# A change to a kernel

A Trainium2 kernel in raw Bass. Each change is traced through the code before it is run; then its result is given, and at the end why.

## The inputs

From the reference program:

~~~python
D_MODEL = 1024
BATCH = 1
SEQ = 1024
DEPTH = 1
DEC_BATCH = 8
DEC_SEQ = 1
PAST_LEN = 8192
PAGE_SIZE = 128
MIX_WIDTH = D_MODEL
HGRN_WIDTH = MIX_WIDTH // 2
HGRN_HEADS = 4
HGRN_DK = HGRN_WIDTH // HGRN_HEADS
HGRN_DV = HGRN_WIDTH // HGRN_HEADS
HGRN_CHUNK = 64
POOL_WIDTH = MIX_WIDTH - HGRN_WIDTH
POOL_WINDOWS = (2, 4, 8, 16)
POOL_GROUPS = len(POOL_WINDOWS)
POOL_GROUP_DIM = POOL_WIDTH // POOL_GROUPS
POOL_STATE = max(POOL_WINDOWS) - 1
IN_PROJ = 4 * HGRN_WIDTH + POOL_WIDTH
MEM_LEN = 256
X_HEADS = 4
X_HEAD_DIM = D_MODEL // X_HEADS
D_FF = -(-8 * D_MODEL // (3 * 256)) * 256
EPS = 1e-6
kernel_name = "hgrn2_pool_hybrid_decode_step"
_drawn_inputs = setup_inputs
def setup_inputs(seed: int = 0) -> dict:
    key = jax.random.key(seed)
    ks = jax.random.split(key, 24)
    f32 = jnp.float32
    nrm = lambda k, s, sc: jax.random.normal(k, s, f32) * sc
    gain = lambda k, s: 1.0 + 0.02 * jax.random.normal(k, s, f32)
    return {
        "x_prompt": nrm(ks[0], (BATCH, SEQ, D_MODEL), 1.0),
        "x_sample": nrm(ks[1], (DEC_BATCH, DEC_SEQ, D_MODEL), 1.0),
        "mem_prompt": nrm(ks[2], (BATCH, MEM_LEN, D_MODEL), 1.0),
        "state_hgrn": nrm(ks[3], (DEPTH, DEC_BATCH, HGRN_HEADS, HGRN_DK, HGRN_DV), 0.3),
        "state_pool": nrm(ks[4], (DEPTH, DEC_BATCH, POOL_STATE, POOL_WIDTH), 1.0),
        "cache_mem_k": nrm(ks[5], (DEPTH, DEC_BATCH, MEM_LEN, X_HEADS, X_HEAD_DIM), 1.0),
        "cache_mem_v": nrm(ks[6], (DEPTH, DEC_BATCH, MEM_LEN, X_HEADS, X_HEAD_DIM), 1.0),
        "g_mix": gain(ks[7], (DEPTH, D_MODEL)),
        "w_in": nrm(ks[8], (DEPTH, D_MODEL, IN_PROJ), D_MODEL ** -0.5),
        "hgrn_lb": nrm(ks[9], (DEPTH + 1, HGRN_WIDTH), 0.1),
        "hgrn_norm": gain(ks[10], (DEPTH, HGRN_WIDTH)),
        "pool_mix": nrm(ks[11], (DEPTH, POOL_GROUPS, POOL_GROUP_DIM, POOL_GROUP_DIM), POOL_GROUP_DIM ** -0.5),
        "pool_scale": gain(ks[12], (DEPTH, POOL_WIDTH)),
        "w_out": nrm(ks[13], (DEPTH, MIX_WIDTH, D_MODEL), MIX_WIDTH ** -0.5),
        "g_mem": gain(ks[14], (DEPTH, D_MODEL)),
        "w_mem_kv": nrm(ks[15], (DEPTH, D_MODEL, 2 * D_MODEL), D_MODEL ** -0.5),
        "g_cross": gain(ks[16], (DEPTH, D_MODEL)),
        "w_cq": nrm(ks[17], (DEPTH, D_MODEL, D_MODEL), D_MODEL ** -0.5),
        "w_co": nrm(ks[18], (DEPTH, D_MODEL, D_MODEL), D_MODEL ** -0.5),
        "g_ffn": gain(ks[19], (DEPTH, D_MODEL)),
        "w_ffn_in": nrm(ks[20], (DEPTH, D_MODEL, 2 * D_FF), D_MODEL ** -0.5),
        "w_ffn_out": nrm(ks[21], (DEPTH, D_FF, D_MODEL), D_FF ** -0.5),
        "g_final": gain(ks[22], (D_MODEL,)),
    }
def setup_inputs(seed=0):
    import zlib
    import numpy as np
    out = dict(_drawn_inputs(seed))
    spreads = {}
    factors = {'hgrn_norm': 8.0,
     'pool_scale': 5.286,
     'g_mem': 2.876,
     'g_cross': 8.0,
     'g_ffn': 4.561,
     'g_final': 2.816}
    for name, (base, spread) in spreads.items():
        noise = np.random.default_rng([zlib.crc32(name.encode()), seed]).standard_normal(out[name].shape)
        drawn = base * np.exp(spread * noise) if base else spread * noise
        out[name] = __import__('jax').numpy.asarray(drawn.astype(out[name].dtype))
    for name, factor in factors.items():
        out[name] = (out[name] * factor).astype(out[name].dtype)
    return out
~~~

## The kernel

This version passes the check below. Parts that the changes do not touch are left out, as marked.

~~~python
from contextlib import ExitStack
import numpy as np
import concourse.bass as bass
from concourse import mybir
from concourse.alu_op_type import AluOpType as ALU
ACT = mybir.ActivationFunctionType
F32 = mybir.dt.float32
F32R = mybir.dt.float32r
I32 = mybir.dt.int32
AX_X = mybir.AxisListType.X
P = 128
D = 1024
KB = D // P
TP = 1024
NS = 8
T = TP + NS
CH = 344
NC = T // CH
H = 4
W = 512
C = 64
MID = (C - 1) // 2
PAIRS = TP // (2 * C)
POOLW = (2, 4, 8, 16)
PAST = 15
M = 256
XD = 256
# ... lines 28 to 32 left out
SCALE = XD ** -0.5
# ... lines 34 to 37 left out
def make_phases():
    ph = [Phase("qfi", 12, NC, 0), Phase("gu", 8, NC, 0), Phase("out", 8, NC, None), Phase("cq", 8, NC, 1),
# ... lines 40 to 42 left out
    n, done, scaled = 0, 4, 0
    for p in ph:
        p.first, p.done, p.scaled = n, done, scaled
# ... lines 46 to 49 left out
def hybrid_layer(nc, t, stop=None):
    t = {name: ap[0] if name in PER_LAYER else ap for name, ap in t.items()}
    phases = make_phases()
    ph = {p.name: p for p in phases}
    after = {a.name: b for a, b in zip(phases, phases[1:])}
    with ExitStack() as ctx:
        def sem(name):
            return ctx.enter_context(nc.semaphore(name))
        base = 16512
        spot = [base]
        def put(name, shape, dt=F32, at=None):
            free = int(np.prod(shape[1:])) * 4
            off = spot[0] if at is None else at
            if at is None:
                spot[0] += (free + 31) // 32 * 32
            assert off + free <= 229344, (name, off + free)
            return nc.alloc_sbuf_tensor_at(name, list(shape), dt, offset=off)
# ... lines 67 to 71 left out
        ident = put("ident", [P, P])
# ... lines 73 to 75 left out
        keep = put("keep", [P, W])
        rb = put("rb", [P, T])
# ... lines 78 to 86 left out
        pad = put("pad", [P, 4])
# ... lines 88 to 90 left out
        Z = T * 4
# ... lines 92 to 118 left out
        r2 = r0 + 16 * Z
# ... lines 120 to 122 left out
        qT = put("qT", [P, KB, T], at=r0)
        o_lo = put("o_lo", [P, KB, T], F32R, at=r0)
        o_hi = put("o_hi", [P, KB, T], F32R, at=r0 + 8 * Z)
        g2 = r0 + 8 * Z
# ... lines 127 to 130 left out
        mjunk = put("mjunk", [P, D], at=g2 + 28672)
        knat = put("knat", [P, 2, D], at=g2 + 16384)
        kvT = put("kvT", [P, 16, M], at=r2)
        vnat = put("vnat", [P, 2, D], at=r2 + 16384)
        rbm = put("rbm", [P, M], at=r2 + 24576 + 12288)
        qs = put("qs", [P, KB, P], at=r2 + 24576)
        pr = put("pr", [P, H, XD], at=r2 + 24576 + 4096)
        prT = put("prT", [P, KB, P], at=r2 + 24576 + 8192)
        smax = put("smax", [P, H], at=r2 + 24576 + 13312)
# ... lines 140 to 151 stand in the diff
        r3 = r0 + 24 * Z
        fa = put("fa", [P, T], at=r3)
        fp = put("fp", [P, 2, CH], at=r3 + Z)
        gfin = put("gfin", [P, D], at=r0)
        ytok = [put(f"ytok{n}", [P, D], at=r0 + 4096 * (n + 1)) for n in range(2)]
        yjunk = put("yjunk", [P, D], at=r0 + 4096 * 3)
        xt = [put(f"xt{n}", [P, D], at=r0 + n * 4096) for n in range(9)]
        junk = put("junk", [P, D], at=r0 + 9 * 4096)
        pm = ctx.enter_context(nc.psum_tensor("pm", [P, 8, 512], F32))
        bank = [pm[:, b, :] for b in range(8)]
        def wide(b0, n=2):
            return pm[:, b0:b0 + n, :].rearrange("p b c -> p (b c)")
# ... lines 164 to 167 left out
        mm_done = sem("mm_done")
        evac = sem("evac")
        const_in = sem("const_in")
        gmix_in = sem("gmix_in")
        setup = sem("setup")
# ... lines 173 to 193 left out
        turned = sem("turned")
        kv_out = sem("kv_out")
        ap_done = sem("ap_done")
# ... lines 197 to 199 left out
        o_done = sem("o_done")
        o_out = sem("o_out")
        stored = sem("stored")
# ... lines 203 to 234 left out
        mem_sq = sem("mem_sq")
        mem_turned = sem("mem_turned")
        mem_step = sem("mem_step")
# ... lines 238 to 243 left out
        sc_done = sem("sc_done")
# ... lines 245 to 250 left out
        pt_out = sem("pt_out")
        pv_done = sem("pv_done")
        pv_hi = sem("pv_hi")
# ... lines 254 to 262 stand in the diff
        sp_turned = sem("sp_turned")
        so_made = sem("so_made")
        silu_made = sem("silu_made")
# ... lines 266 to 301 left out
        def _(sp):
            def load_stripe(p, i, s, wait=True):
# ... lines 304 to 307 left out
                src = v[:, :, bass.ds(i * step + (off + extra), P)]
                sp.dma_start(raw[:, s, 0:kb, :], src).then_inc(raw_in[s], 16)
            for n in range(9):
                src = t["x_prompt"][0, n * P:(n + 1) * P, :] if n < 8 else t["x_sample"].rearrange("b o d -> (b o) d")
# ... lines 312 to 330 left out
            for p in live:
# ... lines 332 to 338 left out
                if p.name == "out":
                    sp.wait_ge(o_done, PAIRS + 2)
                    sp.wait_ge(S0_made, PAIRS + 1)
                    sp.dma_start(t["hgrn_prompt"][0].rearrange("h k v -> k h v"), hg["S0"][:, :, :]).then_inc(stored, 16)
                    sp.dma_start(past[0:NS * PAST, :],
                                 t["state_pool"].rearrange("b r c -> (b r) c")).then_inc(past_in, 16)
                    sp.dma_start(pmix[:, :, :], t["pool_mix"].rearrange("g c d -> c g d")).then_inc(misc_in, 16)
                    for b in range(NS):
                        if b >= 2:
                            sp.wait_ge(new_made, 2 * b - 2)
                        sp.dma_start(s_old[b % 2][:, :, :],
                                     t["state_hgrn"][b].rearrange("h k v -> k h v")).then_inc(old_in[b % 2], 16)
                if p.name == "cq":
# ... lines 352 to 388 stand in the diff
                rows = P if n < 8 else NS
                sp.wait_ge(y_made, n + 1)
                dst = t["y_prompt"][0, n * P:(n + 1) * P, :] if n < 8 else t["y_sample"].rearrange("b o d -> (b o) d")
# ... lines 392 to 397 left out
            sp.wait_ge(stored, 16 * 5)
# ... lines 399 to 405 left out
        def pairs(eng, p, body):
            n = p.stripes // 2
            with eng.Fori(0, n - 1) as i:
                body(i, False)
            body(n - 1, True)
        @block.gpsimd
        def _(pool):
            pool.memset(ident[:, :], 0.0).then_inc(setup, 1)
            pool.wait_ge(setup, 1)
            pool.affine_select(out=ident[:, :], in_=ident[:, :], compare_op=ALU.not_equal, fill=1.0, base=0,
                               pattern=[[-1, P]], channel_multiplier=1).then_inc(setup, 1)
            pool.memset(ones[:, :], 1.0).then_inc(setup, 1)
            pool.memset(cmaskf[:, :], 1.0).then_inc(setup, 1)
            pool.wait_ge(setup, 4)
            pool.affine_select(out=cmaskf[:, :], in_=cmaskf[:, :], compare_op=ALU.is_ge, fill=0.0, base=0,
                               pattern=[[1, P]], channel_multiplier=-1).then_inc(setup, 1)
            pool.wait_ge(setup, 5)
            pool.memset(cmaskf[0:C, C:P], 0.0).then_inc(setup, 1)
            pool.wait_ge(setup, 6)
            pool.tensor_copy(cmask[:, :], cmaskf[:, :]).then_inc(setup, 1)
            pool.memset(keep[:, :], 1.0).then_inc(setup, 1)
            pool.wait_ge(setup, 8)
            pool.memset(keep[:, :].rearrange("p (n c) -> p n c", c=C)[:, :, 0:1], 0.0).then_inc(setup, 1)
            pool.memset(eps[:, :], EPS).then_inc(setup, 1)
            pool.memset(pad[:, :], 0.0).then_inc(sq_made, 2)
            def gain_stripe(p, i, s):
                pool.wait_ge(raw_in[s], p.first * 8 + 16 * i + 16)
                g = gains[:, p.gain, :].unsqueeze(2).to_broadcast([P, KB, P])
                pool.tensor_tensor(raw[:, s, :, :], raw[:, s, :, :], g, ALU.mult).then_inc(gain_on, 1)
            def v_copy(i, s):
                p_ = 2 * i + s
                pool.wait_ge(evac, ph["gu"].done)
                pool.wait_ge(turned, p_ + 1)
                pool.tensor_copy(hg["iv"][:, :, :], i_[:, :, bass.ds(p_ * P, P)]).then_inc(iv_made, 1)
            def pooling():
# ... lines 441 to 445 left out
                pool.wait_ge(evac, ph["out"].done)
                pool.wait_ge(o_done, PAIRS + 2)
                pool.wait_ge(u_turned, 1)
                for g, w in enumerate(POOLW):
                    cur = u_[:, g, 0:TP]
                    for l in range(g + 1):
                        dst, sh = (pa, pb)[l % 2][:, :], 1 << l
                        step(pool.tensor_tensor(dst[:, sh:TP], cur[:, sh:TP], cur[:, 0:TP - sh], ALU.add))
                        step(pool.tensor_copy(dst[:, 0:sh], cur[:, 0:sh]))
                        cur = dst
                    for c in range(w - 1):
                        step(pool.tensor_scalar(cur[:, c:c + 1], cur[:, c:c + 1], w / (c + 1.0), None, ALU.mult))
# ... lines 458 to 463 stand in the diff
                slot = (3 * s + c) % 2
                pool.wait_ge(xsum, at + e + 1)
                pool.wait_ge(setup, 10)
                pool.tensor_tensor(xsq[:, slot, :], xnew[:, slot, :], xnew[:, slot, :], ALU.mult).then_inc(sq_made, 1)
                pool.wait_ge(sq_made, at + e + 3)
                cc = sqacc[:, c * CH:(c + 1) * CH]
                pool.tensor_tensor(cc, cc, xsq[:, slot, :], ALU.add).then_inc(sq_added, 1)
                pool.wait_ge(sq_added, at + e + 1)
            for p in live:
                if p.name == "out":
                    pooling()
                if p.name in ("out", "co"):
                    pool.wait_ge(evac, p.done + 1)
                    pool.memset(sqacc[:, :], 0.0).then_inc(pool_zero, 1)
                    pool.wait_ge(pool_zero, 1 if p.name == "out" else 2)
                    def body(i, last):
                        if last:
                            gain_stripe(after[p.name], 0, 0)
                        for s in range(2):
# ... lines 483 to 488 stand in the diff
                    pool.wait_ge(gmix_in, 16)
                ahead = p.name in ("cq", "in0")
                if ahead:
                    gain_stripe(p, 0, 1)
                with pool.Fori(1 if ahead else 0, p.stripes // 2) as i:
# ... lines 494 to 498 left out
        def _(act):
            def split_hi(p, i, s, free):
# ... lines 501 to 503 left out
                if free is not None:
                    act.wait_ge(mm_done, free)
                act.activation(w_hi[s][:, :, :], raw[:, s, :, :], ACT.Copy).then_inc(hi_made, 1)
            def split_next(p, i, s, last):
                n = nxt(p, i, s, last)
                if n:
                    split_hi(*n, free=p.done + 2 * p.chunks * i + s * p.chunks)
            split_hi(phases[0], 0, 0, None)
            act.wait_ge(chain, 1)
            act.wait_ge(setup, 10)
# ... lines 514 to 578 left out
            def mixer_end():
# ... lines 580 to 610 left out
                for g in range(H):
                    for c in range(NC):
# ... lines 613 to 615 left out
                        act.activation(y_hi[:, 4 + g, c * CH:(c + 1) * CH], bank[3 + e % 3][:, 0:CH], ACT.Copy,
                                       scale=pscale[:, g:g + 1]).then_inc(yb_hi, 1)
            def norm_factors(n):
# ... lines 619 to 621 left out
                act.wait_ge(evac, ph["cq"].done if n == 1 else ph["in0"].done)
                act.activation(r3_, pm[:, 3:6, 0:CH], ACT.Ln, scale=1.0 / D, bias=eps[:, 0:1]).then_inc(rb_made, 1)
                act.wait_ge(rb_made, 2 * n)
                act.activation(r3_, r3_, ACT.Exp, scale=-0.5).then_inc(rb_made, 1)
            def split_only(p):
                def body(i, last):
                    for s in range(2):
                        split_next(p, i, s, last)
                pairs(act, p, body)
            def memory_in():
                for n in range(2):
                    act.wait_ge(mem_in, 32)
                    if n:
                        act.wait_ge(mem_sq, n)
                    act.activation(mjunk[:, :], mtok[:, n, :], ACT.Square,
                                   accum_out=ss[:, 9 + n:10 + n]).then_inc(mem_sq, 1)
                act.wait_ge(mem_sq, 2)
                act.activation(rtok[:, 9:11], ss[:, 9:11], ACT.Ln, scale=1.0 / D, bias=eps[:, 0:1]).then_inc(mem_sq, 1)
                act.wait_ge(mem_sq, 3)
                act.activation(rtok[:, 9:11], rtok[:, 9:11], ACT.Exp, scale=-0.5).then_inc(mem_sq, 1)
            def q_block(n):
                if not isinstance(n, int) or n:
                    act.wait_ge(sc_done, n)
                act.wait_ge(evac, ph["kv"].done)
                act.activation(qs[:, :, :], qT[:, :, bass.ds(n * P, P)], ACT.Copy).then_inc(qs_made, 1)
            def exps(n):
                act.wait_ge(mx_made, n + 1)
                if not isinstance(n, int) or n:
                    act.wait_ge(pt_done, n)
                for h in range(H):
# ... lines 652 to 659 stand in the diff
                        q_block(n + 1)
                    act.wait_ge(pt_done, n + 1)
                    act.wait_ge(pv_done, n + 1)
                    act.activation(prT[:, :, :], wide(2).rearrange("p (k c) -> p k c", k=KB), ACT.Copy).then_inc(pt_out, 1)
                    if more:
                        exps(n + 1)
                with act.Fori(0, PAIRS - 1) as n:
                    body(n, True)
# ... lines 668 to 674 stand in the diff
                    mixer_end()
                    split_only(p)
                    norm_factors(1)
                elif p.name == "cq":
# ... lines 679 to 687 stand in the diff
                elif p.name.startswith("in"):
                    g0 = int(p.name[2:])
                    def body(i, last):
                        split_next(p, i, 0, last)
                        for c in range(NC):
                            act.wait_ge(evac, p.done + 6 * i + c + 1)
                            cc = fa[:, c * CH:(c + 1) * CH]
                            act.activation(cc, cc, ACT.Silu).then_inc(silu_made, 1)
                            if c == 1:
                                split_next(p, i, 1, last)
# ... lines 698 to 700 left out
            if stop is None:
                for n in range(9):
# ... lines 703 to 712 left out
                    act.activation(fac[0:rows, n:n + 1], fac[0:rows, n:n + 1], ACT.Exp, scale=-0.5).then_inc(yfac, 1)
        @block.vector
        def _(dve):
            dve.memset(ss[:, :], 1.0).then_inc(chain, 1)
            dve.memset(fac[:, 1:16], 0.0).then_inc(evac, 4)
            dve.memset(rtok[:, :], 0.0).then_inc(o_out, 1)
            dve.memset(fac[:, 0:1], 0.0).then_inc(pv_out, 1)
# ... lines 720 to 724 left out
            for n in range(9):
                cols = P if n < 8 else NS
                dve.wait_ge(x_turned, n + 1)
                src = wide(3 + 2 * (n % 2)).rearrange("p (k c) -> p k c", k=KB)[:, :, 0:cols]
# ... lines 729 to 773 left out
            def weigh(i, s):
                n = 2 * i + s
                qv, kv = q_[:, :, bass.ds(n * P, P)], f_[:, :, bass.ds(n * P, P)]
# ... lines 777 to 832 left out
            def mixer_end():
# ... lines 834 to 836 left out
                for b in range(NS):
                    so, sn, at_b = s_old[b % 2], s_new[b % 2], slice(TP + b, TP + b + 1)
# ... lines 839 to 881 left out
            def residual(p):
                at = 0 if p.name == "out" else 8 * NC
                def body(i, last):
                    for s in range(2):
                        for c in range(NC):
                            e = 6 * i + 3 * s + c
                            xn = xnew[:, (3 * s + c) % 2, :]
                            xh = x_hi[:, bass.ds(2 * i + s, 1), c * CH:(c + 1) * CH].squeeze(1)
                            xl = x_lo[:, bass.ds(2 * i + s, 1), c * CH:(c + 1) * CH].squeeze(1)
                            dve.wait_ge(sq_made, at + e + 1)
                            dve.wait_ge(mm_done, p.done + e + 1)
                            dve.tensor_tensor(xn, bank[c][:, 0:CH], xh.bitcast(F32), ALU.add).then_inc(evac, 1)
                            dve.wait_ge(evac, p.done + e + 1)
                            dve.tensor_tensor(xn, xn, xl.bitcast(F32), ALU.add).then_inc(xsum, 1)
                            dve.wait_ge(xsum, at + e + 1)
                            dve.tensor_scalar(xh, xn, 1.0, None, ALU.mult).then_inc(xh_made, 1)
                            dve.wait_ge(xh_made, at + e + 1)
                            dve.tensor_tensor(xl, xn, xh.bitcast(F32), ALU.subtract).then_inc(xl_made, 1)
                            if c == 0:
                                n = nxt(p, i, s, last)
                                if n:
                                    split_lo(n)
                pairs(dve, p, body)
            def queries(p):
                dve.wait_ge(rb_made, 3)
                def body(i, last):
                    for s in range(2):
                        for c in range(NC):
                            plain_evac(p, i, s, c, qT[:, bass.ds(2 * i + s, 1), c * CH:(c + 1) * CH].squeeze(1))
                            if c == 0:
                                n = nxt(p, i, s, last)
                                if n:
                                    split_lo(n)
                pairs(dve, p, body)
                for n in range(2):
                    dve.wait_ge(mem_turned, n + 1)
                    if n:
                        dve.wait_ge(mem_step, 3)
                    dve.tensor_tensor(mf[:, :, :], wide(3 + 2 * n).rearrange("p (k c) -> p k c", k=KB),
                                      gmem[:, :].unsqueeze(2).to_broadcast([P, KB, P]), ALU.mult).then_inc(mem_step, 1)
                    dve.wait_ge(mem_step, 3 * n + 1)
                    mh, ml = m_hi[:, :, n * P:(n + 1) * P], m_lo[:, :, n * P:(n + 1) * P]
                    dve.tensor_copy(mh, mf[:, :, :]).then_inc(mem_step, 1)
                    dve.wait_ge(mem_step, 3 * n + 2)
                    dve.tensor_tensor(ml, mf[:, :, :], mh.bitcast(F32), ALU.subtract).then_inc(mem_step, 1)
                dve.wait_ge(rbm_wide, 1)
# ... lines 928 to 938 stand in the diff
                pairs(dve, p, body)
# ... lines 940 to 945 stand in the diff
                    dve.tensor_reduce(smax[:, :], wide(0).rearrange("p (h m) -> p h m", h=H), AX_X,
                                      ALU.max).then_inc(mx_step, 1)
                    dve.wait_ge(mx_step, n + 1)
                    dve.tensor_scalar(nmax[:, :], smax[:, :], -SCALE, None, ALU.mult).then_inc(mx_made, 1)
                def normalize(n):
                    dve.wait_ge(ex_made, n + 1)
                    dve.reciprocal(rden[:, :], den[:, :]).then_inc(rd_made, 1)
                    dve.wait_ge(rd_made, n + 1)
                    dve.tensor_tensor(pr[:, :, :], pr[:, :, :], rden[:, :].unsqueeze(2).to_broadcast([P, H, XD]),
                                      ALU.mult).then_inc(p_made, 1)
                def outputs_(n):
                    dve.wait_ge(pv_done, n + 2)
                    src = wide(4).rearrange("p (k c) -> p k c", k=KB)
                    oh = o_hi[:, :, bass.ds(n * P, P)]
                    dve.tensor_scalar(oh, src, 1.0, None, ALU.mult).then_inc(pv_hi, 1)
# ... lines 961 to 966 stand in the diff
                    maxima(n + 1)
# ... lines 968 to 998 stand in the diff
                    for c in range(NC):
                        plain_evac(p, i, 0, c, fa[:, c * CH:(c + 1) * CH])
                        if c == 0:
                            split_lo(nxt(p, i, 0, last))
                    for c in range(NC):
                        plain_evac(p, i, 1, c, fp[:, c % 2, :])
                        n = 3 * (f0 + i) + c + 1
                        dve.wait_ge(evac, p.done + 6 * i + 3 + c + 1)
                        dve.wait_ge(silu_made, n)
                        dve.tensor_tensor(fp[:, c % 2, :], fp[:, c % 2, :], fa[:, c * CH:(c + 1) * CH],
                                          ALU.mult).then_inc(fprod, 1)
                        sh = s_hi[:, bass.ds(i, 1), c * CH:(c + 1) * CH].squeeze(1)
                        sl = s_lo[:, bass.ds(i, 1), c * CH:(c + 1) * CH].squeeze(1)
                        dve.wait_ge(fprod, n)
                        dve.tensor_scalar(sh, fp[:, c % 2, :], 1.0, None, ALU.mult).then_inc(s_hi_made, 1)
                        dve.wait_ge(s_hi_made, n)
                        dve.tensor_tensor(sl, fp[:, c % 2, :], sh.bitcast(F32), ALU.subtract).then_inc(s_made, 1)
                        if c == 0:
                            split_lo(nxt(p, i, 1, last))
                pairs(dve, p, body)
            def ffn_down(p):
                first = p.name == "down0"
                if not first:
                    dve.wait_ge(acc_made, 8 * NC)
                    dve.wait_ge(evac, p.done)
                def body(i, last):
                    for s in range(2):
                        for c in range(NC):
                            e = 6 * i + 3 * s + c
                            at_ = (bass.ds(2 * i + s, 1), slice(c * CH, (c + 1) * CH))
                            a = acc[:, at_[0], at_[1]].squeeze(1)
                            dve.wait_ge(mm_done, p.done + e + 1)
                            add = x_hi[:, at_[0], at_[1]].squeeze(1).bitcast(F32) if first else a
                            dve.tensor_tensor(a, bank[c][:, 0:CH], add, ALU.add).then_inc(evac, 1)
                            if first:
                                dve.wait_ge(evac, p.done + e + 1)
                                dve.tensor_tensor(a, a, x_lo[:, at_[0], at_[1]].squeeze(1).bitcast(F32),
                                                  ALU.add).then_inc(acc_made, 1)
                            if c == 0:
                                n = nxt(p, i, s, last)
                                if n:
                                    split_lo(n)
# ... lines 1041 to 1057 left out
            if stop is None:
                dve.wait_ge(gfin_in, 16)
                for n in range(9):
# ... lines 1061 to 1064 left out
                    dve.scalar_tensor_tensor(ytok[n % 2][0:rows, :], wide(3 + 2 * (n % 2))[0:rows, :],
                                             fac[0:rows, n:n + 1], gfin[0:rows, :], ALU.mult, ALU.mult).then_inc(y_made, 1)
        @block.tensor
        def _(pe):
            def stripe_chunk(p, i, s, c, hi, lo, kb=KB, cols=CH, out=None):
# ... lines 1070 to 1075 left out
                last.then_inc(mm_done, 1)
            def chunk(p, i, s, c, hi, lo, kb=KB):
                if c == 0:
                    pe.wait_ge(lo_made, p.first + 2 * i + s + 1)
                pe.wait_ge(evac, p.done + 6 * i + 3 * s - 2 + c)
                stripe_chunk(p, i, s, c, hi, lo, kb)
            pe.wait_ge(setup, 10)
            for n in range(9):
                rows = P if n < 8 else NS
                pe.wait_ge(x_in[n], 16)
                if n >= 2:
                    pe.wait_ge(x_split, 2 * (n - 1))
# ... lines 1088 to 1095 stand in the diff
            for n in range(9):
                cols = P if n < 8 else NS
                last = pe.matmul(wide(5, 3)[:, n * P:n * P + cols], rtok[:, n:n + 1].to_broadcast([P, P]),
                                 ident[:, 0:cols], start=True, stop=True)
            last.then_inc(r_wide, 1)
            with pe.Fori(0, 6) as i:
                for s in range(2):
                    for c in range(NC):
                        chunk(ph["qfi"], i, s, c, x_hi, x_lo)
            def turn(i, s):
# ... lines 1106 to 1113 left out
                last.then_inc(turned, 1)
            def scores(i, s):
# ... lines 1116 to 1126 left out
                last.then_inc(ap_done, 1)
# ... lines 1128 to 1210 left out
            def memory_in():
                pe.wait_ge(mem_in, 32)
                pe.wait_ge(rb_made, 3)
                for n in range(2):
                    for k in range(KB):
                        last = pe.transpose(wide(3 + 2 * n)[:, k * P:(k + 1) * P], mtok[:, n, k * P:(k + 1) * P], ident[:, :])
                    last.then_inc(mem_turned, 1)
                pe.wait_ge(mem_sq, 4)
                for n in range(2):
                    last = pe.matmul(bank[7][:, n * P:(n + 1) * P], rtok[:, 9 + n:10 + n].to_broadcast([P, P]),
                                     ident[:, :], start=True, stop=True)
                last.then_inc(rbm_wide, 1)
                pe.wait_ge(mem_step, 6)
# ... lines 1224 to 1229 stand in the diff
                        stripe_chunk(p, i, s, 0, m_hi, m_lo, cols=M, out=bank[s][:, 0:M])
                pe.wait_ge(evac, ph["co"].done)
                for x in range(4):
                    if x >= 2:
                        pe.wait_ge(kv_nat, x - 1)
                    for k in range(KB):
# ... lines 1236 to 1241 stand in the diff
                    if not isinstance(n, int) or n:
                        pe.wait_ge(ex_made, n)
                    for h in range(H):
                        for d in range(2):
                            last = pe.matmul(wide(0)[:, h * XD:(h + 1) * XD], qs[:, 2 * h + d, :], kvT[:, 2 * h + d, :],
                                             start=(d == 0), stop=(d == 1))
                    last.then_inc(sc_done, 1)
# ... lines 1249 to 1255 left out
                def values(n):
                    pe.wait_ge(pt_out, n + 1)
                    pe.wait_ge(pv_out, n + 1)
                    for h in range(H):
                        for d in range(2):
                            for a in range(2):
                                last = pe.matmul(wide(4)[:, (2 * h + d) * P:(2 * h + d + 1) * P],
# ... lines 1263 to 1301 stand in the diff
                    mixer_end()
                    product(p, y_hi, y_lo)
                elif p.name == "cq":
                    norm_sums(1)
                    product(p, x_hi, x_lo)
                elif p.name == "kv":
# ... lines 1308 to 1314 stand in the diff
                    if p.name == "in0":
                        norm_sums(2)
                    product(p, x_hi, x_lo)
# ... lines 1318 to 1322 left out
            if stop is None:
                pe.wait_ge(evac, phases[-1].done + 8 * NC)
# ... lines 1325 to 1356 left out
~~~

## The check

Each version is built for the chip and then run in the instruction-level simulator with its race detector on. The run must end, and the outputs must be finite and agree with the reference within bounds. A version can fail by a data race, a semaphore race, a deadlock, NaN or inf, wrong values, a read of memory that it has not written, or a refusal by the build. The simulator fills memory that was never written with NaN and refuses most reads of bytes that still belong to an earlier tile. The race detector takes semaphore waits and drains, with what follows from them, as order. Queue order serves between TensorE's matmuls and transposes, except in the row-tile case below; on another engine it does not order a compute instruction's write after an earlier compute instruction's read, whatever the distance. It also counts as data races, when nothing orders them, two engines on one PSUM bank and 32-partition quadrant, reads included; two matmuls from different row tiles of one tiling mode into one bank and quadrant; and two Pool instructions in which different Q7 cores both read or both write the same 16 partitions, the cores being counted from each operand's start partition. A wait on an engine's compute instruction covers its earlier compute instructions. Most reads of SBUF or PSUM bytes last written under another tensor's name are refused, padding included.

## Change 1, to the kernel above

~~~diff
--- before.py
+++ after.py
@@ -140,12 +140,17 @@
         nmax = put("nmax", [P, H], at=r2 + 24576 + 13312 + 32)
         den = put("den", [P, H], at=r2 + 24576 + 13312 + 64)
         rden = put("rden", [P, H], at=r2 + 24576 + 13312 + 96)
-        kc = [put(f"kc{n}", [P, 2, D], at=r2 + n * 8192) for n in range(2)]
-        vc = [put(f"vc{n}", [P, 2, D], at=r2 + 16384 + n * 8192) for n in range(2)]
-        ssc = put("ssc", [P, 2, NS * H], at=r2 + 32768)
-        sp_ = put("sp_", [32, 2, P], at=r2 + 33024)
-        spT = put("spT", [P, 2, NS * H], at=r2 + 34048)
-        sst = put("sst", [32, 8], at=r2 + 34304)
+        kc = [put(f"kc{n}", [P, D], at=g2 + 24576 + n * 4096) for n in range(2)]
+        vc = [put(f"vc{n}", [P, D], at=r2 + 38400 + n * 4096) for n in range(2)]
+        ssc = put("ssc", [P, 2, NS * H], at=r2 + 38016)
+        sst = put("sst", [32, 8], at=r2 + 38272)
+        ssx = put("ssx", [P, 2, H], at=r2 + 38304)
+        qcol = put("qcol", [P, KB], at=r2 + 38336)
+        sp_ = put("sp_", [NS * H, 2, P], at=r2 + 24576 + 12288)
+        so = put("so", [NS * H, D], at=r2)
+        smask = keep[:, 0:256].rearrange("p (b c) -> p b c", b=NS)
+        spT = keep[:, 256:320].rearrange("p (a c) -> p a c", a=2)
+        spz = keep[:, 320:384].rearrange("p (a c) -> p a c", a=2)
         s_lo = put("s_lo", [P, KB, T], F32R, at=r0)
         s_hi = put("s_hi", [P, KB, T], F32R, at=r0 + 8 * Z)
         acc = put("acc", [P, KB, T], at=r2)
@@ -254,9 +259,15 @@
         pv_out = sem("pv_out")
         kc_in = [sem(f"kc_in{s}") for s in range(2)]
         vc_in = [sem(f"vc_in{s}") for s in range(2)]
+        qc_made = sem("qc_made")
         sq_w = sem("sq_w")
+        ssx_made = sem("ssx_made")
         ssc_made = sem("ssc_made")
         sv_done = sem("sv_done")
+        smask_made = sem("smask_made")
+        spz_made = sem("spz_made")
+        so_out = sem("so_out")
+        so_turned = sem("so_turned")
         ssc_turned = sem("ssc_turned")
         ssm = sem("ssm")
         sex = sem("sex")
@@ -352,37 +363,38 @@
                     sp.wait_ge(mm_done, p.done)
                     for n in range(2):
                         sp.dma_start(mtok[:, n, :], t["mem_prompt"][0, n * P:(n + 1) * P, :]).then_inc(mem_in, 16)
+                def load_keys(i, s):
+                    if not isinstance(i, int):
+                        sp.wait_ge(ssc_made, 2 * i + s)
+                    sp.dma_start(kc[s][:, :], k_rows[bass.ds(i * M + s * P, P), :]).then_inc(kc_in[s], 16)
+                def load_values(n, s):
+                    if not isinstance(n, int):
+                        sp.wait_ge(sv_done, 2 * n + s)
+                    sp.dma_start(vc[s][:, :], v_rows[bass.ds(n * M + s * P, P), :]).then_inc(vc_in[s], 16)
+                if p.name == "kv":
+                    k_rows = t["cache_mem_k"].rearrange("b m h d -> (b m) (h d)")
+                    v_rows = t["cache_mem_v"].rearrange("b m h d -> (b m) (h d)")
+                    sp.wait_ge(mem_step, 6)
+                    sp.wait_ge(mem_sq, 2)
+                    for s in range(2):
+                        load_keys(0, s)
                 with sp.Fori(at, p.stripes // 2) as i:
                     for s in range(2):
                         load_stripe(p, i, s)
+                        if p.name == "kv":
+                            load_keys(i, s)
                 if p.name == "kv":
+                    for s in range(2):
+                        load_values(0, s)
                     load_stripe(ph["co"], 0, 0)
                     load_stripe(ph["co"], 0, 1)
                     sp.wait_ge(kv_nat, 2)
                     sp.dma_start(t["mem_k"][0].rearrange("(a p) h d -> p a (h d)", p=P), knat[:, :, :]).then_inc(kn_out, 16)
                     sp.wait_ge(kv_nat, 4)
                     sp.dma_start(t["mem_v"][0].rearrange("(a p) h d -> p a (h d)", p=P), vnat[:, :, :]).then_inc(stored, 16)
-                    def load_cache(n):
-                        if n >= 2:
-                            sp.wait_ge(ssc_made, n - 1)
-                        sp.dma_start(kc[n % 2][:, :, :], t["cache_mem_k"][n].rearrange(
-                            "(a p) h d -> p a (h d)", p=P)).then_inc(kc_in[n % 2], 16)
-                    def load_values(n):
-                        if n >= 2:
-                            sp.wait_ge(sv_done, n - 1)
-                        sp.dma_start(vc[n % 2][:, :, :], t["cache_mem_v"][n].rearrange(
-                            "(a p) h d -> p a (h d)", p=P)).then_inc(vc_in[n % 2], 16)
-                    sp.wait_ge(sc_done, PAIRS)
-                    sp.wait_ge(stored, 16 * 5)
-                    load_cache(0)
-                    load_cache(1)
-                    sp.wait_ge(pv_done, PAIRS + 1)
-                    load_values(0)
-                    load_values(1)
-                    for n in range(2, NS):
-                        load_cache(n)
-                    for n in range(2, NS):
-                        load_values(n)
+                    with sp.Fori(1, NS) as n:
+                        for s in range(2):
+                            load_values(n, s)
             sp.wait_ge(mm_done, phases[-1].done + 8 * NC)
             sp.dma_start(gfin[:, :], t["g_final"].unsqueeze(0).to_broadcast([P, D])).then_inc(gfin_in, 16)
             for n in range(9):
@@ -458,6 +470,19 @@
                     step(pool.tensor_scalar(cur, cur, 1.0 / w, None, ALU.mult))
                     pool.tensor_tensor(u_[:, g, 0:TP], cur, u_[:, g, 0:TP], ALU.subtract).then_inc(pooled, 1)
                     pool.wait_ge(pooled, g + 1)
+            def sample_values():
+                pool.wait_ge(evac, p.done)
+                pool.memset(smask[:, :, :], 0.0).then_inc(smask_made, 1)
+                pool.wait_ge(smask_made, 1)
+                for b in range(NS):
+                    last = pool.memset(smask[:, b, b * H:(b + 1) * H], 1.0)
+                last.then_inc(smask_made, 1)
+                with pool.Fori(0, NS) as n:
+                    pool.wait_ge(sv_done, 2 * n + 1)
+                    pool.wait_ge(ssm, 5)
+                    pool.wait_ge(smask_made, 2)
+                    pool.tensor_tensor(spz[:, :, :], spT[:, :, :], smask[:, bass.ds(n, 1), :].to_broadcast([P, 2, NS * H]),
+                                       ALU.mult).then_inc(spz_made, 1)
             def squares(p, i, s, c):
                 e = 6 * i + 3 * s + c
                 at = 0 if p.name == "out" else 8 * NC
@@ -483,6 +508,8 @@
                             for c in range(NC):
                                 squares(p, i, s, c)
                     pairs(pool, p, body)
+                if p.name == "kv":
+                    sample_values()
                 if p.gain is None:
                     continue
                 if p is phases[0]:
@@ -652,8 +679,22 @@
                     last = act.activation(pr[:, h, :], wide(0)[:, h * XD:(h + 1) * XD], ACT.Exp, scale=SCALE,
                                           bias=nmax[:, h:h + 1], accum_out=den[:, h:h + 1])
                 last.then_inc(ex_made, 1)
+            def sample_q(b):
+                if not isinstance(b, int):
+                    act.wait_ge(sq_w, b)
+                act.wait_ge(evac, ph["kv"].done)
+                act.activation(qcol[:, :].unsqueeze(2), qT[:, :, bass.ds(TP + b, 1)], ACT.Copy).then_inc(qc_made, 1)
+            def keys_values(p):
+                sample_q(0)
+                def body(i, last):
+                    split_next(p, i, 0, last)
+                    if not last:
+                        sample_q(i + 1)
+                    split_next(p, i, 1, last)
+                pairs(act, p, body)
             def attention():
                 q_block(0)
+                sample_softmax()
                 exps(0)
                 def body(n, more):
                     if more:
@@ -668,7 +709,7 @@
                 body(PAIRS - 1, False)
             def sample_softmax():
                 act.wait_ge(ssm, 2)
-                act.activation(sp_[:, :, :], bank[4][0:32, 0:M].rearrange("p (a c) -> p a c", a=2), ACT.Exp, scale=SCALE,
+                act.activation(sp_[:, :, :], bank[7][0:32, 0:M].rearrange("p (a c) -> p a c", a=2), ACT.Exp, scale=SCALE,
                                bias=sst[:, 1:2], accum_out=sst[:, 2:3]).then_inc(sex, 1)
             for p in live[2:]:
                 if p.name == "out":
@@ -679,9 +720,10 @@
                     split_only(p)
                     memory_in()
                 elif p.name == "kv":
-                    split_only(p)
+                    keys_values(p)
                     attention()
-                    sample_softmax()
+                    act.wait_ge(sv_done, 2 * NS + 1)
+                    act.activation(so[:, :], wide(6)[0:NS * H, :], ACT.Copy).then_inc(so_out, 1)
                 elif p.name == "co":
                     split_only(p)
                     norm_factors(2)
@@ -928,11 +970,24 @@
                 dve.tensor_copy(rbm[:, :], bank[7][:, 0:M]).then_inc(rbm_made, 1)
                 dve.wait_ge(rbm_made, 1)
             def keys_values(p):
+                def sample_scores(i, s):
+                    dve.wait_ge(sq_w, i + 1)
+                    dve.wait_ge(kc_in[s], 16 * i + 16)
+                    dve.wait_ge(ssc_made, 2 * i + s + 1)
+                    dve.wait_ge(setup, 10)
+                    for h in range(H):
+                        kk = kc[s][:, h * XD:(h + 1) * XD]
+                        last = dve.tensor_tensor_reduce(kk, kk, wide(2)[:, h * XD:(h + 1) * XD], 1.0, 0.0,
+                                                        ALU.mult, ALU.add, ssx[:, s, h:h + 1])
+                    last.then_inc(ssx_made, 1)
+                    dve.wait_ge(ssx_made, 2 * i + s + 1)
+                    dve.tensor_scalar(ssc[:, s, bass.ds(i * H, H)], ssx[:, s, :], 1.0, None, ALU.mult).then_inc(ssc_made, 1)
                 def body(i, last):
                     for s in range(2):
                         n = nxt(p, i, s, last)
                         if n:
                             split_lo(n)
+                        sample_scores(i, s)
                         dve.wait_ge(mm_done, p.done + 2 * i + s + 1)
                         dve.tensor_tensor(kvT[:, bass.ds(2 * i + s, 1), :].squeeze(1), bank[s][:, 0:M], rbm[:, :],
                                           ALU.mult).then_inc(evac, 1)
@@ -940,6 +995,15 @@
                 for x in range(4):
                     dve.wait_ge(kv_turned, x + 1)
                     dve.tensor_copy((knat, vnat)[x // 2][:, x % 2, :], wide(3 + 2 * (x % 2))).then_inc(kv_nat, 1)
+                    if x == 1:
+                        dve.wait_ge(ssc_turned, 1)
+                        dve.tensor_reduce(sst[:, 0:1], bank[7][0:32, 0:M], AX_X, ALU.max).then_inc(ssm, 1)
+                        dve.wait_ge(ssm, 1)
+                        dve.tensor_scalar(sst[:, 1:2], sst[:, 0:1], -SCALE, None, ALU.mult).then_inc(ssm, 1)
+                dve.wait_ge(sex, 1)
+                dve.reciprocal(sst[:, 3:4], sst[:, 2:3]).then_inc(ssm, 1)
+                dve.wait_ge(ssm, 3)
+                dve.tensor_scalar(sp_[:, :, :], sp_[:, :, :], sst[:, 3:4], None, ALU.mult).then_inc(ssm, 1)
             def attention():
                 def maxima(n):
                     dve.wait_ge(sc_done, n + 1)
@@ -961,6 +1025,8 @@
                     dve.wait_ge(pv_hi, n + 1)
                     dve.tensor_tensor(o_lo[:, :, bass.ds(n * P, P)], src, oh.bitcast(F32), ALU.subtract).then_inc(pv_out, 1)
                 maxima(0)
+                dve.wait_ge(sp_turned, 1)
+                dve.tensor_copy(spT[:, :, :], bank[7][:, 256:320].rearrange("p (a b) -> p a b", a=2)).then_inc(ssm, 1)
                 normalize(0)
                 dve.wait_ge(kn_out, 16)
                 with dve.Fori(0, PAIRS - 1) as n:
@@ -968,31 +1034,16 @@
                     normalize(n + 1)
                     outputs_(n)
                 outputs_(PAIRS - 1)
-                dve.wait_ge(pv_out, PAIRS + 1)
-                for b in range(NS):
-                    dve.wait_ge(kc_in[b % 2], 16 * (b // 2 + 1))
-                    dve.wait_ge(sq_w, b + 1)
-                    for a in range(2):
-                        for h in range(H):
-                            kk = kc[b % 2][:, a, h * XD:(h + 1) * XD]
-                            last = dve.tensor_tensor_reduce(kk, kk, wide(2 * (b % 2))[:, h * XD:(h + 1) * XD], 1.0, 0.0,
-                                                            ALU.mult, ALU.add, ssc[:, a, b * H + h:b * H + h + 1])
-                    last.then_inc(ssc_made, 1)
-                dve.wait_ge(ssc_turned, 1)
-                dve.tensor_reduce(sst[:, 0:1], bank[4][0:32, 0:M], AX_X, ALU.max).then_inc(ssm, 1)
-                dve.wait_ge(ssm, 1)
-                dve.tensor_scalar(sst[:, 1:2], sst[:, 0:1], -SCALE, None, ALU.mult).then_inc(ssm, 1)
-                dve.wait_ge(sex, 1)
-                dve.reciprocal(sst[:, 3:4], sst[:, 2:3]).then_inc(ssm, 1)
-                dve.wait_ge(ssm, 3)
-                dve.tensor_scalar(sp_[:, :, :], sp_[:, :, :], sst[:, 3:4], None, ALU.mult).then_inc(ssm, 1)
-                dve.wait_ge(sp_turned, 1)
-                dve.tensor_copy(spT[:, :, :], bank[5][:, 0:64].rearrange("p (a b) -> p a b", a=2)).then_inc(ssm, 1)
-                dve.wait_ge(sv_done, NS)
-                src = bank[6][:, 0:64].rearrange("p (k b) -> p k b", k=KB)
-                dve.tensor_copy(o_hi[:, :, TP:T], src).then_inc(so_made, 1)
+                dve.wait_ge(so_turned, 1)
+                src = bank[0][:, 0:256].rearrange("p (k b h) -> p k b h", k=KB, h=H)
+                for h in range(H):
+                    last = dve.tensor_copy(o_hi[:, 2 * h:2 * h + 2, TP:T], src[:, 2 * h:2 * h + 2, :, h])
+                last.then_inc(so_made, 1)
                 dve.wait_ge(so_made, 1)
-                dve.tensor_tensor(o_lo[:, :, TP:T], src, o_hi[:, :, TP:T].bitcast(F32), ALU.subtract).then_inc(so_made, 1)
+                for h in range(H):
+                    last = dve.tensor_tensor(o_lo[:, 2 * h:2 * h + 2, TP:T], src[:, 2 * h:2 * h + 2, :, h],
+                                             o_hi[:, 2 * h:2 * h + 2, TP:T].bitcast(F32), ALU.subtract)
+                last.then_inc(so_made, 1)
             def ffn_in(p):
                 f0 = int(p.name[2:])
                 def body(i, last):
@@ -1088,8 +1139,8 @@
                 for k in range(KB):
                     last = pe.transpose(wide(3 + 2 * (n % 2))[:, k * P:k * P + rows],
                                         xt[n][0:rows, k * P:(k + 1) * P], ident[0:rows, 0:rows])
-                    if n == 0 and k < 5:
-                        last.then_inc((mm_done, turned, ap_done, o_done, pv_done)[k], (4, 1, 1, 2, 1)[k])
+                    if n == 0 and k < 6:
+                        last.then_inc((mm_done, turned, ap_done, o_done, pv_done, ssc_made)[k], (4, 1, 1, 2, 1, 1)[k])
                 last.then_inc(x_turned, 1)
             pe.wait_ge(x_split, 18)
             pe.wait_ge(r_made, 1)
@@ -1224,6 +1275,12 @@
                 pe.wait_ge(evac, ph["kv"].done)
             def keys_values(p):
                 with pe.Fori(0, p.stripes // 2) as i:
+                    pe.wait_ge(qc_made, i + 1)
+                    pe.wait_ge(ssc_made, 2 * i + 1)
+                    for k in range(KB):
+                        last = pe.matmul(wide(2)[:, k * P:(k + 1) * P], qcol[:, k:k + 1].to_broadcast([P, P]),
+                                         ident[:, :], start=True, stop=True)
+                    last.then_inc(sq_w, 1)
                     for s in range(2):
                         pe.wait_ge(lo_made, p.first + 2 * i + s + 1)
                         pe.wait_ge(evac, p.done + 2 * i + s - 1)
@@ -1236,6 +1293,11 @@
                         last = pe.transpose(wide(3 + 2 * (x % 2))[:, k * P:(k + 1) * P],
                                             kvT[:, 8 * (x // 2) + k, (x % 2) * P:(x % 2 + 1) * P], ident[:, :])
                     last.then_inc(kv_turned, 1)
+                    if x == 1:
+                        pe.wait_ge(ssc_made, 2 * NS + 1)
+                        for a in range(2):
+                            last = pe.transpose(bank[7][0:32, a * P:(a + 1) * P], ssc[:, a, :], ident[:, :])
+                        last.then_inc(ssc_turned, 1)
             def attention():
                 def scores_(n):
                     pe.wait_ge(qs_made, n + 1)
@@ -1263,39 +1325,37 @@
                                                  vnat[:, a, h * XD + d * P:h * XD + (d + 1) * P], prT[:, 2 * h + a, :],
                                                  start=(a == 0), stop=(a == 1))
                     last.then_inc(pv_done, 1)
+                def sample_values(n, stop):
+                    pe.wait_ge(spz_made, n + 1)
+                    for s in range(2):
+                        pe.wait_ge(vc_in[s], 16 * n + 16)
+                        for d in range(2):
+                            last = pe.matmul(bank[6 + d][0:NS * H, :], spz[:, s, :], vc[s][:, d * 512:(d + 1) * 512],
+                                             start=False, stop=stop and s == 1)
+                        last.then_inc(sv_done, 1)
                 scores_(0)
+                pe.wait_ge(ssm, 4)
+                for a in range(2):
+                    last = pe.transpose(bank[7][:, 256 + a * 32:256 + (a + 1) * 32], sp_[:, a, :], ident[0:32, 0:32])
+                last.then_inc(sp_turned, 1)
                 pe.wait_ge(kv_nat, 4)
+                pe.wait_ge(ssm, 5)
+                for d in range(2):
+                    last = pe.matmul(bank[6 + d][0:NS * H, :], pad[:, 0:1].to_broadcast([P, NS * H]), rb[:, 0:512],
+                                     start=True, stop=False)
+                last.then_inc(sv_done, 1)
                 with pe.Fori(0, PAIRS - 1) as n:
                     scores_(n + 1)
                     turn_p(n)
+                    sample_values(n, False)
                     values(n)
                 turn_p(PAIRS - 1)
+                sample_values(NS - 1, True)
                 values(PAIRS - 1)
-            def sample_attention():
-                for b in range(NS):
-                    pe.wait_ge(pt_out if b < 2 else ssc_made, PAIRS if b < 2 else b - 1)
-                    for k in range(KB):
-                        last = pe.matmul(wide(2 * (b % 2))[:, k * P:(k + 1) * P],
-                                         qT[:, k, TP + b:TP + b + 1].to_broadcast([P, P]), ident[:, :],
-                                         start=True, stop=True)
-                    last.then_inc(sq_w, 1)
-                pe.wait_ge(ssc_made, NS)
-                pe.wait_ge(pv_out, PAIRS + 1)
-                for a in range(2):
-                    last = pe.transpose(bank[4][0:32, a * P:(a + 1) * P], ssc[:, a, :], ident[:, :])
-                last.then_inc(ssc_turned, 1)
-                pe.wait_ge(ssm, 4)
-                for a in range(2):
-                    last = pe.transpose(bank[5][:, a * 32:(a + 1) * 32], sp_[:, a, :], ident[0:32, 0:32])
-                last.then_inc(sp_turned, 1)
-                pe.wait_ge(ssm, 5)
-                for b in range(NS):
-                    pe.wait_ge(vc_in[b % 2], 16 * (b // 2 + 1))
-                    for k in range(KB):
-                        for a in range(2):
-                            last = pe.matmul(bank[6][:, k * NS + b:k * NS + b + 1], vc[b % 2][:, a, k * P:(k + 1) * P],
-                                             spT[:, a, b * H + k // 2:b * H + k // 2 + 1], start=(a == 0), stop=(a == 1))
-                    last.then_inc(sv_done, 1)
+                pe.wait_ge(so_out, 1)
+                for k in range(KB):
+                    last = pe.transpose(bank[0][:, k * 32:(k + 1) * 32], so[:, k * P:(k + 1) * P], ident[0:32, 0:32])
+                last.then_inc(so_turned, 1)
                 pe.wait_ge(so_made, 2)
             for p in live[2:]:
                 if p.name == "out":
@@ -1308,7 +1368,6 @@
                     memory_in()
                     keys_values(p)
                     attention()
-                    sample_attention()
                 elif p.name == "co":
                     product(p, o_hi, o_lo)
                 elif p.name.startswith("in"):
~~~

### Trace

1. Hunks in order.
- Allocations: `kc` becomes two [P, D] tiles at g2+24576 and g2+28672. `vc` goes to r2+38400. `ssc`, `sst`, `ssx`, `qcol` fill r2+38016..38368. `sp_` goes to r2+36864 and `so` to r2. `smask`, `spT`, `spz` become views of `keep`.
- Semaphores: six are added (`qc_made`, `ssx_made`, `smask_made`, `spz_made`, `so_out`, `so_turned`).
- SP: half-batch key loads run inside the kv loop and value loads after it. `sp.wait_ge(sc_done, PAIRS)`, `sp.wait_ge(stored, 16 * 5)` and the `pv_done` wait go.
- Pool: `sample_values` builds the mask and `spz`.
- ACT: `sample_q` is added, `sample_softmax` comes early on bank 7, `so` is evacuated.
- DVE: scores run inside kv, the softmax steps after them, and the output copies read bank 0.
- PE: `ssc_made` is seeded at k = 5. q broadcasts go to banks 2-3, score transposes to bank 7, accumulation to banks 6-7, and `so` transposes to bank 0.

2. Addresses. Z = 4128 and r2 = g2 + 33024. `kc` ends at g2+32768, inside the region. `rden` ends at r2+38000, `ssc` runs 38016..38272, `sst` to 38304, `ssx` to 38336, `qcol` to 38368, and `vc` 38400..46592; none of these overlap. The printed top of this region was `fp` at r2+39904. The value of r0 is in left-out lines, so the total cannot be formed. `smask` takes 256 floats, `spT` 64, `spz` 64: 384 of the 512 in `keep`.

3. Does SP block before kv's first stripe is loaded? `sp.wait_ge(mem_step, 6)` needs DVE past cq's last body, which splits the next phase's first stripe. That stripe must be loaded earlier. The value of `at` and any preloading lie in lines 332 to 338, left out. With `at` = 1 and stripes 0 preloaded, the waits can be met, and the key counts fit too. This question stays open on unseen lines and carries no verdict.

4. Key counts. `ssc_made` starts at 1 from the PE. `load_keys(0, s)` gives `kc_in` 16. For i = 1, s = 0 SP waits for 2, which is scores (0,0) done; for s = 1 it waits for 3. For i = 7 the waits are 14 and 15. DVE waits for `kc_in[s]` 16i+16. Ahead of scores (i,1), DVE needs stripe (i+1,0), which SP loads after `load_keys(i, 1)`; that wait, 2i+1, was met by scores (i-1,1). No cycle appears. The write over `mjunk` follows `mem_sq` 2, and `mem_step` 6 covers the last `mf` work; the exact offset of `mf` is left out.

5. q broadcast. ACT writes `qcol` for b = 0, and for b = i+1 after `sq_w` i+1. PE waits for `qc_made` i+1 and `ssc_made` 2i+1 before rewriting banks 2-3. At i = 0 that value is the seed; at i = 7 it is 15, scores (6,1) done. The stationary column broadcast against `ident` gives q along the free axis. kv's products use banks 0-1. DVE reads `ssx` after `ssx_made` 2i+s+1 and writes `ssc[:, s, 4i:4i+4]`, so all 32 columns are filled. The final `ssc_made` is 17, which equals PE's wait of `2 * NS + 1`.

6. Bank 7. PE transposes the scores after 17; DVE reduces after `ssc_turned`; ACT exponentiates after `ssm` 2; DVE scales after `sex`, giving `ssm` 4. PE then transposes into columns 256..319, DVE copies them (`ssm` 5), and PE runs the zeroing matmul. Every two-engine pair has a wait between its accesses. `sp_` overlays `rbm`, whose last DVE read is covered by `ssm` 2. Could this deadlock? `maxima(0)` needs `sc_done` 1 from `scores_(0)`, which PE issues before its `ssm` waits. It closes.

7. Value accumulation. `pad` is zero, so the `start=True` matmul writes zeros over [0:32, 512] of banks 6 and 7 and opens both groups. Nothing else starts a group there: scores use 0-1, `turn_p` 2-3, values 4-5. By the Trainium skill on PSUM, a `first_mm` clears only its own bank and quadrants, so both groups keep their bits. `sv_done` is 1 after zeroing, then 2n+2 and 2n+3. Pool rewrites `spz` at `sv_done` 2n+1: 1, 3, ..., 15. SP reloads `vc[0]` for n = 1 at 2 and `vc[1]` at 3. ACT waits for 17 = 1 + 16. The Pool operands are all SBUF.

8. Output layout. `so` row b*4+h is transposed to bank 0 column k*32 + b*4 + h. The view `(k b h)` with slices 2h:2h+2 picks head h's features. ACT's score reads of bank 0 precede `so_out`, and `so` over `kvT` follows every `scores_`. The [P, 2, 8] shapes agree.

9. Removed waits. What did `sp.wait_ge(stored, 16 * 5)` protect? The mem_v store, `sp.dma_start(t["mem_v"]... vnat[:, :, :]).then_inc(stored, 16)`, is a DMA read of `vnat`. Before, SP waited for its completion ahead of the cache loads; DVE waited for `kc_in`, so everything later on DVE followed the store. The new SP stream goes straight to `with sp.Fori(1, NS) as n`, whose waits are on `sv_done`.

10. Who overwrites `vnat`? It sits at r2+16384..24576. `acc` is at r2 with 33024 bytes, so it covers `vnat` whole. `ffn_down` on down0 writes it: `dve.tensor_tensor(a, bank[c][:, 0:CH], add, ALU.add).then_inc(evac, 1)`, behind `mm_done` and its operands. For slices near k = 4, byte 16512, the write lands on `vnat`.

11. Does another wait order the two? DVE's `kn_out` covers only the `knat` store, a separate and earlier DMA. The `kv_nat` waits order the store after DVE's copies, the opposite direction. `vc_in` and `raw_in` belong to other DMAs. The Trainium skill's DMA page says completion is not FIFO per issuing engine, so a later load's semaphore does not show that this store has finished reading. The remaining printed `sp.wait_ge(stored, 16 * 5)` stands after the final output loop, well past down0. DVE's dispatch lines 1041 to 1057 are left out; the printed `ffn_down` body has no such wait. The DMA read and DVE's `acc` writes are therefore unordered in the printed code, even if in time the store would be long finished.

12. Other uses of the dropped waits. `sc_done` and `pv_done` guarded the old `kc` and `vc` over `kvT` and `vnat`. The new `kc` lies under `o_hi`; `outputs_` writes follow `ssc_turned`, which follows `ssc_made` 17. These close. The `vnat` store lost the `stored` wait.

13. Weighing. Counts, banks and the arithmetic close as far as printed. The space total and `at` rest on unseen lines. The fault found is a write-after-read on `vnat`'s bytes: the mem_v DMA read against DVE's `acc` write in down0, unordered since the `stored` wait went. Being a matter of order rather than timing, it holds on every schedule. The forecast is a data race, with a pass possible if an unseen line orders the store.

Verdict before the run: it fails with a data race (chance of passing: 32 in 100).

### Result

The version passed the check.

## Why change 1 passed

A near version failed with a data race:

~~~text
RaceCondition: Single-core race (core 0)
WRITE(kc1_129) without proper synchronization with prior op WRITE(mjunk_116) which is Activation instruction #161, but this WRITE is only synchronized with Activation instructions through #159. The current op is SDMA packets on HWDGE queue of SP (qSPDynamicHW) engines 0,1,2,3,4,5,6,7,8,9,10,11,12,13,14,15 (#68 on engine 0).
Prior Instruction I-1512 : ACT Activation wait:S[mem_sq]>=1 out=[dt.float32@mjunk_116_set:[[1024, 128], [1, 1024]], dt.float32@ss_69_set+10:[[16, 128], [1, 1]]] in=[dt.float32@mtok_114_set+1024:[[2048, 128], [1, 1024]], 0, 1, 0] func=ActivationFunctionType.Square  update:S[mem_sq]++1
[cut]
~~~

From that version to this one:

~~~diff
--- before.py
+++ after.py
@@ -376,4 +376,5 @@
                     v_rows = t["cache_mem_v"].rearrange("b m h d -> (b m) (h d)")
                     sp.wait_ge(mem_step, 6)
+                    sp.wait_ge(mem_sq, 2)
                     for s in range(2):
                         load_keys(0, s)
~~~

The easiest place to break is `kc1`: `kc` 1 sits at g2+28672, the 4096 bytes of `mjunk`, ACT's scratch for `Square` of the memory rows. The near version's message names that pair: WRITE(kc1_129) by an SP DMA against WRITE(mjunk_116), I-1512, ordered only through Activation #159 while the write is #161. I-1512 waits for mem_sq>=1 and writes `ss` column 10, so it is the second `Square`.

`sp.wait_ge(mem_step, 6)` does not cover it. DVE's `mem_step` chain follows `mem_turned`, and PE issues those transposes before its own `pe.wait_ge(mem_sq, 4)`. The added `sp.wait_ge(mem_sq, 2)` is met only after both Squares, so the write is ordered. The rule, from the message, is that a DMA write needs a semaphore path from another engine's earlier write of those bytes. Before the change `kc` lay at r2, away from `mjunk`.

The `vnat` hazard has a printed chain too. The store is a read; `vc` loads for n = 1 to 7 follow it on SP's queue, PE waits for each, and `acc` comes later through `mm_done`. The DMA page lets a later descriptor's completion on one engine's queue show earlier reads finished; both transfers span 128 partitions, hence 16 engines. Whether the checker used this path is not shown.

On a chip. No chip run of this version is shown, and a pass in the simulator leaves that open.

The trace in hindsight. Step 11 went wrong. It said a later load's semaphore "does not show that this store has finished reading". The page's non-FIFO remark concerns a later transfer on fewer engines, and a write not yet landed. For one queue of one SDMA engine the page states that a later completion guarantees earlier descriptors finished reading, which is all a write over `vnat` needs. The printed `sp.dma_start(vc[s][:, :], ...)` after the mem_v store, with `pe.wait_ge(vc_in[s], 16 * n + 16)`, would have shown it; step 11 dismissed `vc_in` as belonging to other DMAs. Step 13 then called the race certain on every schedule.

Step 10's overlap is right but begins sooner than the k = 4 it names: k = 3 of `acc`, bytes 12384 to 16512, already reaches `vnat` at 16384. Step 4 closed `mjunk` correctly, though in half a line, without saying why `mem_step` 6 alone would not do.

To carry over. When a wait on a DMA's completion is removed, separate reuse after its read from reuse after its write, and follow later DMAs on the same queue and engines before calling the read unordered. When a buffer moves onto another engine's scratch, check that a wait covers the last writer of that scratch.
